# A change to a kernel

A Trainium2 kernel in raw Bass. Each change is traced through the code before it is run; then its result is given, and at the end why.

## The inputs

From the reference program:

~~~python
D_MODEL = 1024
BATCH = 1
SEQ = 256
DEPTH = 2
HEAD_DIM = 64
D_MIX = D_MODEL
POOL_WIDTH = D_MIX // 4
POOL_WINDOWS = (2, 4, 8, 16)
POOL_GROUP = POOL_WIDTH // len(POOL_WINDOWS)
MOBA_WIDTH = D_MIX // 4
MOBA_HEADS = MOBA_WIDTH // HEAD_DIM
MOBA_BLOCK = 256
MOBA_TOPK = 3
MOBA_QCHUNK = 32
DIL_WIDTH = D_MIX // 4
DIL_HEADS = DIL_WIDTH // HEAD_DIM
DILATIONS = ((128, 1), (512, 4), (2048, 16))
CONV_WIDTH = D_MIX - POOL_WIDTH - MOBA_WIDTH - DIL_WIDTH
CONV_KERNEL = 31
ROPE_THETA = 500000.0
ROPE_DIMS = HEAD_DIM // 4
D_FF = 2816
RMS_EPS = 1e-6
LN_EPS = 1e-5
NEG_INF = -1e30
OFF_POOL = 0
OFF_MOBA = OFF_POOL + POOL_WIDTH
OFF_DIL = OFF_MOBA + 3 * MOBA_WIDTH
OFF_CONV = OFF_DIL + 3 * DIL_WIDTH
D_IN = OFF_CONV + 2 * CONV_WIDTH
GRID_W = 64
CTX_LEN = 256
EPS = 1e-6
NEG_INF_2 = -1e30
MIX_WIDTH = D_MODEL
A_GROUPS = 4
A_CHUNK = 128
A_WIDTH = MIX_WIDTH // 2
A_GDIM = A_WIDTH // A_GROUPS
B_HEADS = 8
B_WIDTH = MIX_WIDTH - A_WIDTH
B_HDIM = B_WIDTH // B_HEADS
def setup_inputs(seed=0):
    out = dict(first_inputs(seed))
    for name, value in second_inputs(seed + 1).items():
        if name != "x":
            out[name + "_2"] = value
    return out
def setup_inputs(seed=0):
    import zlib
    import numpy as np
    out = dict(_drawn_inputs(seed))
    spreads = {}
    factors = {'conv_b': 6.396,
     'conv_ln_b': 8.0,
     'a_b_s_2': 3.235,
     'a_v_g_2': 5.624,
     'b_rpb_2': 6.343,
     'c_q_g_2': 8.0,
     'c_k_g_2': 8.0,
     'conv_b_2': 5.417}
    for name, (base, spread) in spreads.items():
        noise = np.random.default_rng([zlib.crc32(name.encode()), seed]).standard_normal(out[name].shape)
        drawn = base * np.exp(spread * noise) if base else spread * noise
        out[name] = __import__('jax').numpy.asarray(drawn.astype(out[name].dtype))
    for name, factor in factors.items():
        out[name] = (out[name] * factor).astype(out[name].dtype)
    return out
~~~

## The kernel

This version passes the check below. Parts that the changes do not touch are left out, as marked.

~~~python
from contextlib import ExitStack
import numpy as np
import concourse.bass as bass
from concourse import mybir
F = mybir.dt.float32
R = mybir.dt.float32r
I32 = mybir.dt.int32
ACT = mybir.ActivationFunctionType
ALU = mybir.AluOpType
AX = mybir.AxisListType.X
MUL, ADD, SUB = ALU.mult, ALU.add, ALU.subtract
DEPTH = 2
NF = 22
SLOTS = 3
# ... lines 15 to 22 left out
    at, out = 0, {}
# ... lines 24 to 29 left out
        self.sem, self.step, self.count, self.at, self.known = sem, step, 0, {}, False
    def tick(self, key):
        self.count += self.step
        self.also(key)
        return self.sem, self.step
# ... lines 35 to 50 left out
def weight_order():
    out = []
    for l in range(DEPTH):
        for f in ("ffn1", "ffn2"):
# ... lines 55 to 57 left out
            if f == "ffn1":
                out += [("w_in", 9 * l + j) for j in (7, 8, 0, 4, 5, 6, 1, 2, 3)]
                out += [("w_out", 4 * l + j) for j in range(4)]
    for l in range(DEPTH):
# ... lines 62 to 71 left out
def program(nc, a, out):
    with ExitStack() as ctx:
        def sb(name, shape, dt=F):
            return ctx.enter_context(nc.sbuf_tensor("s_" + name, shape, dt))
        raw = sb("raw", [128, SLOTS, 2048])
        wh = sb("wh", [128, SLOTS, 2048], R)
        wl = sb("wl", [128, SLOTS, 2048], R)
# ... lines 79 to 103 left out
        def signal(name, step=1):
            signals.append(Signal(ctx.enter_context(nc.semaphore("s_" + name)), step))
            return signals[-1]
        vec_in, ca_in, pos_in = (signal(n, 16) for n in ("vec_in", "ca_in", "pos_in"))
        norm_in, x_in = signal("norm_in", 16), [signal(f"x_in{i}", 16) for i in range(2)]
        first_raw = [signal(f"first_raw{i}", 16) for i in range(2)]
        cb_in, ctx_in, out_done = (signal(n, 16) for n in ("cb_in", "ctx_in", "out_done"))
        raw_in = [signal(f"raw_in{i}", 16) for i in range(SLOTS)]
        ada_in = [signal(f"ada_in{i}", 16) for i in range(2)]
        bias_in = [signal(f"bias_in{i}", 16) for i in range(4)]
        product = signal("product")
        w_high, x_high, squared, rooted = (signal(n) for n in ("w_high", "x_high", "squared", "rooted"))
        gated, copied, exped, turned = (signal(n) for n in ("gated", "copied", "exped", "turned"))
# ... lines 117 to 122 stand in the diff
        modulated, angle, centred, mixed = (signal(n) for n in ("modulated", "angle", "centred", "mixed"))
        gain_diag, y_out, shifted_low = (signal(n) for n in ("gain_diag", "y_out", "shifted_low"))
        biased, cleared = (signal(n) for n in ("biased", "cleared"))
        rows_in, rows_summed = signal("rows_in", 16), signal("rows_summed")
        multiplied, folded = signal("multiplied"), signal("folded")
# ... lines 128 to 130 left out
        def one(name):
            i, n = c1_at[name]
            return cb[:, i:i + n]
# ... lines 134 to 139 left out
        def f32(ap):
            return ap.bitcast(F)
        def pair(ap):
            return ap.rearrange("p (a t) -> p a t", t=256)
# ... lines 144 to 152 left out
        unit = {nj: u for u, nj in enumerate(order)}
        four = unit["ffn2_down", 11]
        place, taken_from, given_to, last, now = [], [], {}, {}, -1
        for u, (name, j) in enumerate(order):
            p = min(range(4 if u < four and name != "w_out" else 3), key=lambda n: last.get(n, -1))
            place.append(p)
            taken_from.append(last.get(p))
            now = max(now, last.get(p, -1))
            given_to.setdefault(now, []).append(u)
# ... lines 162 to 167 stand in the diff
            return t[:, place[u], :].rearrange("p (k n) -> p k n", k=8)
        Xt = X[:, 0, :, :].rearrange("p (t k) n -> p t (k n)", t=2)
        Rb = aux[:, 1, 256:512]
# ... lines 171 to 193 left out
        def piece_in(prev, b):
            return resid[prev, b if prev[0] != "mix" else b // 2 * 2 + 1]
        before = {("mix", 0): ("ffn1", 0), ("ffn2", 0): ("mix", 0), ("ffn1", 1): ("ffn2", 0), ("mix", 1): ("ffn1", 1),
                  ("ffn2", 1): ("mix", 1), ("final", 0, 0): ("ffn2", 1)}
        def gain(s, k):
            return v({"mix": "mix_norm"}.get(s[0], s[0] + "_norm"), 8 * s[1] + k)
# ... lines 200 to 206 left out
        U = big[:, 9728:10272].rearrange("p (c t) -> p c t", t=272)
        W1 = big[:, 10272:10816].rearrange("p (c t) -> p c t", t=272)
        W2 = aux[:, :, :].rearrange("p a t -> p (a t)")[:, 0:544].rearrange("p (c t) -> p c t", t=272)
# ... lines 210 to 252 left out
        def bound_product(B, b):
            return (B, "y", b) if B[0] == "m" else (("conv", B[1]), "down", B[2], b)
# ... lines 255 to 278 left out
        def mixer_heads(l):
            heads = []
            for kind in "dm":
                for h in range(4):
                    rb, c = 64 * (h % 2), h // 2
                    mk = pair(one("dilated" if kind == "d" else "causal"))
                    heads.append({
                        "W": (128, 256), "scale": 1.0,
                        "mask": lambda q, mk=mk: [(0, 128 + 128 * q, mk[:, q, 0:128 + 128 * q])],
                        "mask_in": [cb_in["one"]],
# ... lines 289 to 292 left out
                        "qk_in": [roped[("mix", l), "q" + kind], roped[("mix", l), "k" + kind]],
                        "v_in": [copied[("mix", l), "v" + kind]]})
            return Heads(
                ("mix", l), heads,
# ... lines 297 to 327 left out
        def even_heads():
            heads = []
            for h in range(16):
                rb, c, ctx_ = 64 * (h % 2), h % 8 // 2, h // 8
                heads.append({
                    "keys": 256 if ctx_ else 512,
                    "mask": None if ctx_ else lambda q, h=h: pair(bias_at[h % 4])[:, q, :],
# ... lines 335 to 357 left out
                lambda p: out_both(p, 0), (4, 5, 6, 7), (0, 1), (2, 3))
        def sync(sp):
            def load(*which):
# ... lines 361 to 367 stand in the diff
            sp.dma_start(raw[:, 0, 0:1024], first[:, 0:1024]).then_inc(*first_raw[0].tick(0))
            sp.dma_start(X[:, 1, 4:8, :], a["x"][:, 4:8, :]).then_inc(*x_in[1].tick(0))
            sp.dma_start(raw[:, 0, 1024:2048], first[:, 1024:2048]).then_inc(*raw_in[0].tick(0))
            sp.dma_start(ca[:, :], a["c_all"]).then_inc(*ca_in.tick(0))
            sp.dma_start(raw[:, 1, 0:1024], second[:, 0:1024]).then_inc(*first_raw[1].tick(1))
            sp.dma_start(raw[:, 1, 1024:2048], second[:, 1024:2048]).then_inc(*raw_in[1].tick(1))
            load(*order[2:3])
            sp.dma_start(ropes[:, 0, :].bitcast(I32), a["pos"]).then_inc(*pos_in.tick(0))
            load(*order[3:4])
            load(*order[4:7])
            sp.dma_start(ada_buf(0), a["w_ada"][0]).then_inc(*ada_in[0].tick(0))
            load(*order[7:9])
            sp.dma_start(ada_buf(1), a["w_ada"][1]).then_inc(*ada_in[1].tick(1))
            load(*order[9:10])
            sp.dma_start(cb[:, 0:c1_n], a["c_one"]).then_inc(*cb_in.tick("one"))
            second = unit["ffn2_gate", 12] + 3
            load(*order[10:second])
            sp.wait_ge(*product[("mix", 1), "out", 3])
            sp.dma_start(cb[:, 0:c2_n], a["c_two"]).then_inc(*cb_in.tick("two"))
            sp.dma_start(X[:, 1, :, :], a["ctx"]).then_inc(*ctx_in.tick(0))
            wo = unit["w_out_ab", 0]
            load(*order[second:wo + 1])
            sp.wait_ge(*resid["pre", 0, 0, 3])
            for h in range(4):
                sp.dma_start(bias_at[h], a["bias"][h]).then_inc(*bias_in[h].tick(h))
            load(*order[wo + 1:wo + 3])
            for h in range(4, 8):
                sp.wait_ge(*masked["even", h // 2 * 2 - 3, h % 2])
                sp.dma_start(bias_at[h % 4], a["bias"][h]).then_inc(*bias_in[h % 4].tick(h))
            load(*order[wo + 3:])
            for p in range(4):
                sp.wait_ge(*resid["out", p])
                sp.dma_start(out[:, 2 * p:2 * p + 2, :], X[:, 1, 2 * p:2 * p + 2, :]).then_inc(*out_done.tick(p))
            sp.wait_ge(*out_done[3])
        def tensor(pe):
# ... lines 403 to 411 left out
                return mm(o, lh, rh, False, stop)
            def x_cols(k, lo, n):
                return xh[:, k, lo:lo + n], xl[:, k, lo:lo + n]
# ... lines 415 to 421 stand in the diff
                        claim(b)
                steps = [(k, c) for k in range(8) for c in range(2)] if k_major else \
                    [(k, c) for c in range(2) for k in range(8)]
# ... lines 425 to 438 left out
            def halves(u, banks, key, x_waits=None, aside={}):
                pe.wait_ge(*w_low[("first half", u) if u < 2 else u])
# ... lines 441 to 444 left out
                for n, (k, c) in enumerate(steps):
                    if n in aside:
                        aside[n]()
                    if x_waits and c == 0:
# ... lines 449 to 455 stand in the diff
                    if k == 7:
# ... lines 457 to 463 stand in the diff
                else:
                    steps = [(k, i) for i in range(len(tiles)) for k in range(8)]
                for n, (k, i) in enumerate(steps):
# ... lines 467 to 499 left out
            def fill():
# ... lines 501 to 509 left out
                for k in range(8):
                    rows = slice(32 * (k % 4), 32 * (k % 4) + 32)
                    m = mm(ps[7][rows, 256:512], c_strip(k, i), w[:, k, :], i == 0 and k < 4, i == 11 and k >= 4)
                m.then_inc(*product.tick(("fill", f)))
            def row_sums(a):
                pe.wait_ge(*cleared["ones"])
# ... lines 516 to 532 left out
                claim(b)
                mm(ps[b][:, 0:256], const("mean256"), T(t)[:, 0:256], True, True).then_inc(*product.tick((key, "rs")))
                freed[b] = after
            def conv_down(s, l, streams, aside={}):
# ... lines 537 to 543 stand in the diff
                    for i, (f, b) in enumerate(todo):
                        if (n, i) in aside:
                            aside[n, i]()
                        t, h, bank = b % 2, b // 2, 4 * q + b
                        if j + f == 0:
                            claim(bank)
                        at, c = 256 * f + 128 * t, slice(4 * f + 2 * h, 4 * f + 2 * h + 2)
                        m = mm3(pair(ps[bank][:, :]), hh[:, n % 2, at:at + 128], hl[:, n % 2, at:at + 128],
                                wide(wh, u)[:, c, :], wide(wl, u)[:, c, :], j + f == 0, j == 10 and f == 1)
# ... lines 553 to 587 left out
            def turn(s, p):
# ... lines 589 to 591 left out
                pe.wait_ge(*resid[prev, p if prev[0] == "mix" else 2 * (p // 2) + 1])
# ... lines 593 to 610 left out
            def turns_beside(s):
                if s == ("ffn1", 0):
                    return {8: to_tokens}
                if before[s][0] == "mix":
                    return {8: lambda: turn(s, 3)}
                return {4: lambda: turn(s, 2), 5: lambda: turn(s, 3)}
            def down_tokens(s, name, l, then, aside):
                for b in range(4):
                    claim(b)
                def part(n, f, b, start, stop):
                    t, h = b % 2, b // 2
                    u = unit[name, 11 * l + n]
                    at = 256 * f + 128 * t
                    c = slice(4 * f + 2 * h, 4 * f + 2 * h + 2)
# ... lines 625 to 631 stand in the diff
                            aside[n]()
                        if f and 11 + n in SUMS_AT[s]:
                            row_sums(SUMS_AT[s][11 + n])
                        for b in range(4):
# ... lines 636 to 642 stand in the diff
                        turn(then, 0)
                        turn(then, 1)
                    for f in range(2):
                        i = part(10, f, b, False, f == 1)
# ... lines 647 to 725 left out
            def unit_values(A, u):
# ... lines 727 to 731 left out
                at = slice(0, 256) if q is None else slice(128 * q, 128 * q + 128)
# ... lines 733 to 749 left out
            def mixer(l):
                s = ("mix", l)
                H = mixer_heads(l)
                at = mixer_bank
                def project(j, after, x_waits=None, aside={}):
                    b = at["in", j]
                    chunks(unit["w_in", 9 * l + j], [b], [(s, "in", j)], 256, x_waits, x_waits is not None, aside=aside)
# ... lines 757 to 763 left out
                def value(j, n, aside):
                    b = at["in", j]
                    tokens(unit["w_in", 9 * l + j], [b], [(s, "in", j)], (0, 1), aside=aside)
                    freed[b] = copied[s, n]
# ... lines 768 to 774 stand in the diff
                    m.then_inc(*product.tick((s, "pool")))
                    freed[b] = mixed[s, "x", 1]
                def by_token_():
# ... lines 778 to 819 left out
                for j in range(4):
                    b = at["out", j]
                    tokens(unit["w_out", 4 * l + j], [b], [(s, "out", j)], (0, 1), None if j else [[w] for w in mix_in],
# ... lines 823 to 1027 left out
        def scalar(act):
            def high(u):
                act.wait_ge(*raw_in[u % SLOTS][u])
                if taken_from[u] is not None:
                    act.wait_ge(*product["unit", taken_from[u]])
                act.activation(wide(wh, u), raw[:, u % SLOTS, :].rearrange("p (k n) -> p k n", k=8),
                               ACT.Copy).then_inc(*w_high.tick(u))
# ... lines 1035 to 1082 left out
            def high_half(u, i):
                act.wait_ge(*(raw_in[u] if i else first_raw[u])[u])
                act.activation(wh[:, u, 1024 * i:1024 * i + 1024], raw[:, u, 1024 * i:1024 * i + 1024],
                               ACT.Copy).then_inc(*w_high.tick(u if i else ("first half", u)))
            def enter_first(s):
# ... lines 1088 to 1106 left out
                act.wait_ge(*cleared["strips"])
# ... lines 1108 to 1300 left out
            def ctx_squares():
# ... lines 1302 to 1307 left out
                for b in range(4):
                    if b == 3:
                        act.wait_ge(*summed[C, 1])
                    act.activation(pair(T((3, 4, 5, 4)[b])), stream(b, 1), ACT.Square).then_inc(*squared.tick((C, b)))
# ... lines 1312 to 1361 left out
            def even():
# ... lines 1363 to 1374 left out
                for j in (2, 3):
                    for n in range(2):
                        act.wait_ge(*product["even", "va", j, n])
                        act.activation(VA[:, 2 * n:2 * n + 2, 256 * (j - 2):256 * (j - 2) + 256],
                                       pair(ps[{0: 4, 1: 0}[n] + j - 2][:, :]), ACT.Gelu_apprx_tanh).then_inc(
# ... lines 1380 to 1494 left out
            def odd():
# ... lines 1496 to 1526 left out
                copy("k0", 0, 6, "k_g", ("odd", "k raw", 0))
                copy("k1", 1, 7, "k_g", ("odd", "k raw", 1))
# ... lines 1529 to 1551 left out
                for n in range(2):
                    act.wait_ge(*product["odd", "v", n])
                    act.activation(Vo[:, 2 * n:2 * n + 2, :], pair(ps[2 + n][:, :]), ACT.Copy).then_inc(
# ... lines 1555 to 1576 left out
            enter(("mix", 0))
# ... lines 1578 to 1581 left out
            enter(("mix", 1))
# ... lines 1583 to 1608 left out
            for p in range(4):
                act.wait_ge(*product["out x", p])
                act.activation(X[:, 1, 2 * p:2 * p + 2, :], pair(ps[4 + p][:, :]), ACT.Copy).then_inc(
                    *copied.tick(("out x", p)))
        def vector(dve):
            def low_part(u):
                dve.wait_ge(*w_high[u])
                dve.tensor_tensor(wide(wl, u), raw[:, u % SLOTS, :].rearrange("p (k n) -> p k n", k=8), f32(wide(wh, u)),
# ... lines 1617 to 1623 stand in the diff
                    dve.wait_ge(summed.sem, summed.count)
                dve.tensor_tensor(acc, acc, t, ADD).then_inc(*summed.tick((key, b)))
            def diagonal(key, R_, t):
                dve.wait_ge(*rooted[key])
# ... lines 1628 to 1632 left out
            def x_low_parts(s, p):
                for c in range(2):
                    dve.wait_ge(*x_high[s, p])
                    dve.scalar_tensor_tensor(out=xl[:, 2 * p + c, 0:256], in0=ps[p][:, 256 * c:256 * c + 256],
                                             scalar=gain(s, 2 * p + c), in1=f32(xh[:, 2 * p + c, 0:256]), op0=MUL,
                                             op1=SUB).then_inc(*x_low.tick((s, "x", 2 * p + c)))
            def residual(s, b):
                dve.wait_ge(*product[s, "down", b])
                dve.scalar_tensor_tensor(out=piece(b), in0=ps[b][:, :], scalar=Rh[:, b % 2:b % 2 + 1], in1=piece(b),
                                         op0=MUL, op1=ADD).then_inc(*resid.tick((s, b)))
            def sums(s):
                dve.wait_ge(*squared[s, 3])
                dve.tensor_tensor(ss, sq[:, 0:2], sq[:, 2:4], ADD).then_inc(*summed.tick(s))
# ... lines 1646 to 1667 left out
            def low_half(u, i):
                at = slice(1024 * i, 1024 * i + 1024)
                dve.wait_ge(*w_high[u if i else ("first half", u)])
                dve.tensor_tensor(wl[:, u, at], raw[:, u, at], f32(wh[:, u, at]), SUB).then_inc(
                    *w_low.tick(u if i else ("first half", u)))
            def enter_first(s):
                for i in range(2):
                    for k in range(4 * i, 4 * i + 4):
                        dve.wait_ge(*x_high[s, k])
                        dve.scalar_tensor_tensor(out=xl[:, k, 0:256], in0=X[:, 1, k, :], scalar=gain(s, k),
                                                 in1=f32(xh[:, k, 0:256]), op0=MUL, op1=SUB).then_inc(
# ... lines 1679 to 1686 left out
                low_part(2)
                low_part(3)
            def hid_low(s, n, hid, j, q):
                dve.wait_ge(*x_high[s, "h", n])
                dve.tensor_tensor(pair(hl[:, n % 2, :]), hid[:, 2 * j:2 * j + 2, 256 * q:256 * q + 256],
                                  f32(pair(hh[:, n % 2, :])), SUB).then_inc(*x_low.tick((s, "h", n)))
            def add_up(s, part, j, i, t):
                for c, b in enumerate(ffn_banks[(2 * j + i) % 3]):
                    dve.wait_ge(*product[s, part, j, c])
                    dve.tensor_reduce(t[:, 256 * c:256 * c + 256], ps[b][:, :].rearrange("p (s t) -> p t s", s=2), AX,
                                      ADD).then_inc(*added.tick((s, part, j, c)))
            def ffn(tag, l, aside={}, beside_down={}):
                s = (tag, l)
                hid = big[:, 0:NF * 256].rearrange("p (c t) -> p c t", t=256)
                for j in range(11):
# ... lines 1702 to 1712 left out
                    dve.tensor_tensor(pair(T(j % 2)), pair(T(j % 2)), both(Rb), MUL).then_inc(*normed.tick((s, "g", j)))
# ... lines 1714 to 1717 left out
                    dve.tensor_tensor(hid[:, 2 * j:2 * j + 2, :], pair(T(j % 2)), pair(T(2 + j % 2)), MUL).then_inc(
# ... lines 1719 to 1753 left out
            def rope_pair(x, m, t, b, dst, cos, sin, t2, final):
                dve.wait_ge(*product[m])
                dve.tensor_tensor(pair(t2), pair(ps[b][:, :]), both(sin), MUL).then_inc(*roped.tick((*x, "sin")))
                dve.tensor_tensor(pair(dst), pair(t), both(cos), MUL).then_inc(*roped.tick((*x, "cos")))
                dve.wait_ge(*roped[(*x, "cos")])
                dve.tensor_tensor(dst, dst, t2, ADD).then_inc(*roped.tick(final))
# ... lines 1760 to 1797 left out
            def out_low(H, p):
                high, low = H.out_at(p)
                dve.wait_ge(*x_high[H.name, "o", p])
                dve.tensor_tensor(low, ps[H.obank[p % len(H.obank)]][:, 0:256], f32(high), SUB).then_inc(*x_low.tick((H.name, "o", p)))
            def unit_maxima(A, u):
                for i, hd in A.pair_of(u):
                    S, parts = ps[A.bank(u, i)], A.parts(u)
                    dve.wait_ge(*product[A.name, "s", u, i])
                    if hd["mask"]:
                        for w in hd["mask_in"]:
                            dve.wait_ge(*w)
                        dve.tensor_tensor(S[:, 0:256], S[:, 0:256], hd["mask"](parts[0][0]), ADD).then_inc(
# ... lines 1810 to 1834 left out
            def mixer(l):
                s = ("mix", l)
# ... lines 1837 to 1840 left out
                dve.tensor_tensor(hc[:, :, 30:286], pair(ps[at["in", 7]][:, :]), both(Rb), MUL).then_inc(
                    *mixed.tick((s, "a")))
                low_after(unit["w_in", 9 * l + 7])
                dve.wait_ge(*product[s, "in", 8])
                dve.tensor_tensor(pair(T(4)), pair(ps[at["in", 8]][:, :]), both(Rb), MUL).then_inc(*mixed.tick((s, "g")))
# ... lines 1846 to 1848 left out
                low_after(unit["w_in", 9 * l + 8])
                dve.wait_ge(*product[s, "in", 0])
                if l:
                    dve.wait_ge(*product[("mix", 0), "pool"])
                dve.tensor_tensor(U[:, :, 16:272], pair(ps[at["in", 0]][:, :]), both(Rb), MUL).then_inc(
# ... lines 1854 to 1856 left out
                dve.tensor_tensor(hc[:, :, 30:286], hc[:, :, 30:286], pair(T(4)), MUL).then_inc(*mixed.tick((s, "h")))
                low_after(unit["w_in", 9 * l])
                taps = [(k, c) for k in range(31) for c in range(2)]
                def conv(n):
                    for k, c in taps[:n]:
                        wk = v("conv_w", 62 * l + 2 * k + c)
                        src = hc[:, c, k:k + 256]
                        if k == 0:
                            dve.wait_ge(*mixed[s, "h"])
                            dve.wait_ge(*cleared["hc", l])
                            i = dve.tensor_scalar(yc[:, c, :], src, wk, v("conv_b", 2 * l + c), MUL, ADD)
                        else:
                            dve.wait_ge(*tapped[s, k - 1, c])
                            i = dve.scalar_tensor_tensor(out=yc[:, c, :], in0=src, scalar=wk, in1=yc[:, c, :], op0=MUL,
                                                         op1=ADD)
                        i.then_inc(*tapped.tick((s, k, c)))
                    del taps[:n]
# ... lines 1874 to 1908 stand in the diff
                    for c in range(2):
                        dve.wait_ge(*x_high[s, "x", 1])
                        dve.scalar_tensor_tensor(out=mix_at(c)[1], in0=ps[at["pool"]][:, 256 * c:256 * c + 256],
                                                 scalar=v("pool_scale", 2 * l + c), in1=f32(mix_at(c)[0]), op0=MUL,
                                                 op1=SUB).then_inc(*mixed.tick((s, "x", c)))
                conv(8)
                used(4)
                rope("qd", 0)
                conv(5)
                rope("kd", 1)
                used(5)
                conv(6)
# ... lines 1921 to 1927 stand in the diff
                over_sums(H, 1)
                rope("km", 1)
                out_low(H, 0)
                conv(8)
                masks(H, 2)
                conv(3)
# ... lines 1934 to 1937 left out
                conv(7)
                over_sums(H, 3)
                conv(62)
# ... lines 1941 to 1956 left out
                for t in range(2):
                    c = ln_col(t)
                    dve.wait_ge(*centred[s, "r", t])
                    dve.tensor_scalar(T(0)[:, 256 * t:256 * t + 256], ps[at["by token"]][:, 256 * t:256 * t + 256],
                                      c[:, 8:9], c[:, 1:2], SUB, MUL).then_inc(*centred.tick((s, t)))
                used(2)
                for c in range(2):
                    dve.wait_ge(*x_high[s, "x", 6 + c])
                    dve.tensor_tensor(mix_at(6 + c)[1], T(2)[:, 256 * c:256 * c + 256], f32(mix_at(6 + c)[0]),
                                      SUB).then_inc(*mixed.tick((s, "x", 6 + c)))
                used(3)
                s2 = ("ffn2", l)
                for j in range(4):
                    dve.wait_ge(*product[s, "out", j])
                    dve.tensor_tensor(Xt[:, :, 256 * j:256 * j + 256], pair(ps[at["out", j]][:, :]),
                                      Xt[:, :, 256 * j:256 * j + 256], ADD).then_inc(*resid.tick((s, j)))
                    if j < 3:
                        low_after(unit["w_out", 4 * l + j])
# ... lines 1975 to 1978 left out
                low_after(unit["w_out", 4 * l + 3])
            def modulation(l):
                flat = mod[:, l, :, :].rearrange("p c s -> p (c s)")
                dve.wait_ge(*product["columns", 2])
                dve.tensor_tensor(flat, ps[7][:, 96 * l:96 * l + 96], v("b_ada", 96 * l, 96), ADD).then_inc(
                    *modulated.tick((l, "sum")))
                g = v("norm_g", 64 * l, 64).rearrange("p (f k s) -> p f k s", k=8, s=2)
                for n, (c, f) in enumerate(((1, 0), (2, 1), (4, 2), (5, 3))):
                    src = mod[:, l, 8 * c:8 * c + 8, :]
                    dve.wait_ge(*modulated[l, "sum"])
                    if n % 2 == 0:
                        i = dve.scalar_tensor_tensor(out=src, in0=src, scalar=1.0, in1=g[:, f], op0=ADD, op1=MUL)
# ... lines 1991 to 1993 left out
            def spread_low(key, s, p, t):
                dve.wait_ge(*x_high[key, p])
                dve.tensor_tensor(xl[:, 2 * p:2 * p + 2, 256 * s:256 * s + 256], pair(t),
                                  f32(xh[:, 2 * p:2 * p + 2, 256 * s:256 * s + 256]), SUB).then_inc(*x_low.tick((key, p)))
            def spread_norm(key, s, tiles, b, parts=range(4)):
                for p in parts:
# ... lines 2000 to 2002 left out
                    dve.tensor_tensor(pair(T(tiles[p])), stream(p, s), both(ps[b][:, 0:256]), MUL).then_inc(
# ... lines 2004 to 2035 left out
            def bound_sum(B, n):
# ... lines 2037 to 2041 left out
                dve.tensor_reduce(bound(q, ("sum", n)), m, AX, ADD).then_inc(*summed.tick((B, n)))
# ... lines 2043 to 2047 left out
            def bound_resid(B):
                q = B[2]
                bound_over(B, 0)
                for b in range(4):
                    dve.wait_ge(*y_out[B, 3])
                    dve.scalar_tensor_tensor(out=half_of(Xs[q], b), in0=half_of(Ys[q], b),
                                             scalar=bound(q, ("over", 0))[:, b % 2:b % 2 + 1], in1=half_of(Xs[q], b),
                                             op0=MUL, op1=ADD).then_inc(*resid.tick((*B, b)))
# ... lines 2056 to 2063 left out
            def bound_low(B, mods, *ps_):
                q = B[2]
                for p in ps_:
# ... lines 2067 to 2069 left out
                    for c in range(2):
                        A, S = mods(2 * p + c, q)
                        dve.wait_ge(*x_high[norm_of(B), p])
                        dve.tensor_scalar(t[:, 256 * c:256 * c + 256], ps[turn_bank[B][p]][:, 256 * c:256 * c + 256],
                                          A, S, MUL, ADD).then_inc(*shifted_low.tick((norm_of(B), p)))
                    dve.wait_ge(*shifted_low[norm_of(B), p])
                    dve.tensor_tensor(xl[:, 2 * p:2 * p + 2, 256 * q:256 * q + 256], pair(t),
                                      f32(xh[:, 2 * p:2 * p + 2, 256 * q:256 * q + 256]), SUB).then_inc(
# ... lines 2078 to 2082 left out
            def even():
# ... lines 2084 to 2101 left out
                dve.wait_ge(*cb_in["two"])
                for t in range(4):
# ... lines 2104 to 2112 left out
                    dve.tensor_scalar(src, src, c[:, 6:7], c[:, 1:2], SUB, MUL).then_inc(*centred.tick(("even", "y", t)))
# ... lines 2114 to 2117 left out
                for g, b in ((0, 4), (1, 5), (2, 0), (3, 3)):
# ... lines 2119 to 2122 left out
                    dve.tensor_tensor(t.rearrange("p (n i) -> p n i", i=128),
                                      ps[b][:, :].rearrange("p (n i) -> p n i", i=128),
                                      bs[:, g, :].unsqueeze(1).to_broadcast([128, 4, 128]), ADD).then_inc(
# ... lines 2126 to 2130 left out
                for n in range(len(H.units) + 3):
# ... lines 2132 to 2135 left out
                    if 9 <= n < 13:
                        g = n - 9
                        dve.wait_ge(*x_high["even", "x", g])
                        dve.tensor_tensor(xl[:, g, :], Ue[:, g, :], f32(xh[:, g, :]), SUB).then_inc(
# ... lines 2140 to 2164 left out
            def conv_ffn(l, streams, aside, chain):
# ... lines 2166 to 2171 left out
                def sides(i, j, bs):
                    for c, b in enumerate(bs):
                        P3, T3 = pair(ps[b][:, :]), pair(T(conv_tile(ns, i, j, c)))
                        subs = [(c, slice(0, 2))] if ns == 2 else [(n, slice(n, n + 1)) for n in range(2)]
                        for k, sl in subs:
                            f = 132 * l + 22 * i + 2 * j + k
                            dve.wait_ge(*shifted[s, i, j, c, subs[-1][0]])
                            dve.scalar_tensor_tensor(out=T3[:, sl, 1:256], in0=P3[:, sl, 0:255], scalar=v("conv_w_2", f),
                                                     in1=T3[:, sl, 1:256], op0=MUL, op1=ADD).then_inc(
                                                         *tapped.tick((s, i, j, c, "left", k)))
                        for k, sl in subs:
                            f = 132 * l + 88 + 22 * i + 2 * j + k
                            dve.wait_ge(*tapped[s, i, j, c, "left", k])
                            dve.scalar_tensor_tensor(out=T3[:, sl, 0:255], in0=P3[:, sl, 1:256], scalar=v("conv_w_2", f),
                                                     in1=T3[:, sl, 0:255], op0=MUL, op1=ADD).then_inc(
# ... lines 2187 to 2224 left out
            def odd():
# ... lines 2226 to 2257 left out
                def turn_k(n):
# ... lines 2259 to 2263 left out
                    dve.tensor_tensor(Ko[:, n, 0:256], Ko[:, n, 0:256], T(5)[:, at], ADD).then_inc(
# ... lines 2265 to 2268 left out
                scale("k1", 1, 3, ("odd", "k raw", 1))
# ... lines 2270 to 2308 left out
            dve.tensor_reduce(pick[:, :], const("ident").rearrange("p (g j) -> p j g", g=4)[:, 0:24, :], AX, ADD).then_inc(
                *picked.tick(0))
            ffn("ffn1", 0, {2: lambda: (angles(), whole_turns(0.0)), 3: lambda: remainders(1), 5: lambda: whole_turns(0.25), 6: lambda: remainders(0)})
            enter(("mix", 0))
# ... lines 2313 to 2316 left out
            enter(("mix", 1))
# ... lines 2318 to 2352 left out
            for k in range(8):
                at = slice(256 * (k % 2), 256 * (k % 2) + 256)
                dve.wait_ge(*copied["out x", k // 2])
                dve.wait_ge(*product["out y", k // 2])
                dve.scalar_tensor_tensor(out=X[:, 1, k, :], in0=ps[k // 2][:, at], scalar=mcol(1, 5, k, 0),
# ... lines 2358 to 2363 stand in the diff
            def load_rows(f):
                pool.dma_start(rows, a["w_ada"][f].rearrange("p (k n) -> p k n", k=8)).then_inc(*rows_in.tick(f))
            def sum_rows(fs):
                pool.wait_ge(*gated["c"])
                load_rows(fs[0])
                for f in fs:
# ... lines 2370 to 2373 left out
                    for k in (0, 4):
                        pool.wait_ge(*multiplied[f, k + 3])
                        pool.tensor_tensor(rows[:, k:k + 2, :], rows[:, k:k + 2, :], rows[:, k + 2:k + 4, :], ADD).then_inc(
                            *folded.tick((f, k)))
                    pool.wait_ge(*folded[f, 4])
                    pool.tensor_tensor(rows[:, 0:2, :], rows[:, 0:2, :], rows[:, 4:6, :], ADD).then_inc(*folded.tick((f, 8)))
# ... lines 2380 to 2382 left out
                    pool.tensor_tensor(row_sum(f), rows[:, 0, :], rows[:, 1, :], ADD).then_inc(*rows_summed.tick(f))
# ... lines 2384 to 2386 left out
            for l in range(DEPTH):
                pool.wait_ge(*cleared["u", 0] if l else cleared["ones"])
                if l:
                    pool.wait_ge(*product["row sums", 47])
                pool.wait_ge(*x_low[("ffn1", l), "h", 10])
                pool.memset(hc[:, :, 0:30], 0.0).then_inc(*cleared.tick(("hc", l)))
                pool.wait_ge(*cleared["hc", l])
# ... lines 2394 to 2399 stand in the diff
            pool.wait_ge(*cleared["u", 1])
            pool.wait_ge(*cb_in["two"])
            for h in range(8):
# ... lines 2403 to 2405 left out
                t = pair(bias_at[h % 4])
                pool.tensor_tensor(t, t, both(two("near")), ADD).then_inc(*biased.tick(h))
# ... lines 2408 to 2417 left out
_NAMES = ["x", "positions", "ffn1_norm", "ffn1_gate", "ffn1_up", "ffn1_down", "mix_norm", "w_in", "pool_w",
          "pool_scale", "conv_w", "conv_b", "conv_ln_g", "conv_ln_b", "w_out", "ffn2_norm", "ffn2_gate", "ffn2_up",
# ... lines 2420 to 2422 left out
def _constants():
# ... lines 2424 to 2432 left out
    same = np.arange(128)[:, None] // 64 == np.arange(128)[None, :] // 64
# ... lines 2434 to 2441 left out
    seen = k <= q
# ... lines 2443 to 2449 left out
    cnt = np.zeros((128, 2, 256))
    for g in range(4):
        cnt[64 * (g % 2):64 * (g % 2) + 64, g // 2] = 1.0 / np.minimum(t, wnd[g])
    c_one = [by_query(causal), by_query(dilated), cnt.reshape(128, 512)]
# ... lines 2454 to 2462 left out
    return c_all.astype(np.float32), [m.astype(np.float32) for m in c_one], [m.astype(np.float32) for m in c_two]
def _layout(i):
    def wide(w):
        w = w.reshape(-1, 8, 128, w.shape[-1] // 256, 256)
        return np.ascontiguousarray(w.transpose(0, 3, 2, 1, 4)).reshape(-1, 128, 2048)
# ... lines 2468 to 2477 left out
    for l in range(2):
        for g in range(4):
            r = slice(64 * (g % 2), 64 * (g % 2) + 64)
# ... lines 2481 to 2527 left out
~~~

## The check

Each version is built for the chip and then run in the instruction-level simulator with its race detector on. The run must end, and the outputs must be finite and agree with the reference within bounds. A version can fail by a data race, a semaphore race, a deadlock, NaN or inf, wrong values, a read of memory that it has not written, or a refusal by the build. The simulator fills memory that was never written with NaN and refuses most reads of bytes that still belong to an earlier tile.

## Change 1, to the kernel above

~~~diff
--- before.py
+++ after.py
@@ -117,6 +117,7 @@
         half, shifted, gain_row, table = (signal(n) for n in ("half", "shifted", "gain_row", "table"))
         evened = signal("evened")
         w_low, x_low, summed, scaled = (signal(n) for n in ("w_low", "x_low", "summed", "scaled"))
+        w_low_pool, windowed = signal("w_low_pool"), signal("windowed")
         normed, hidden, resid, tapped = (signal(n) for n in ("normed", "hidden", "resid", "tapped"))
         added, picked = signal("added"), signal("picked")
         roped, masked, row_max, divided = (signal(n) for n in ("roped", "masked", "row_max", "divided"))
@@ -162,6 +163,10 @@
             last[p] = u
             if name == "w_out":
                 last[3] = u
+        pool_lows = {l: [unit["w_in", 9 * l + 2], unit["w_in", 9 * l + 3], unit["w_out", 4 * l]] for l in range(DEPTH)}
+        lows_on_pool = pool_lows[0] + pool_lows[1]
+        def lowered(u):
+            return (w_low_pool if u in lows_on_pool else w_low)[u]
         def wide(t, u):
             if place[u] == 3:
                 return (xh if t is wh else xl)[:, :, 256:512]
@@ -361,7 +366,7 @@
                 for name, j in which:
                     u = unit[name, j]
                     if u >= SLOTS:
-                        sp.wait_ge(*w_low[u - SLOTS])
+                        sp.wait_ge(*lowered(u - SLOTS))
                     sp.dma_start(raw[:, u % SLOTS, :], a[name][j]).then_inc(*raw_in[u % SLOTS].tick(u))
             first, second = a[order[0][0]][order[0][1]], a[order[1][0]][order[1][1]]
             sp.dma_start(X[:, 1, 0:4, :], a["x"][:, 0:4, :]).then_inc(*x_in[0].tick(0))
@@ -415,7 +420,7 @@
             def w_cols(u, k, lo, n):
                 return wide(wh, u)[:, k, lo:lo + n], wide(wl, u)[:, k, lo:lo + n]
             def chunks(u, banks, keys, N, x_waits=None, k_major=False, lo=0, aside={}, at=None, last=True):
-                pe.wait_ge(*w_low[u])
+                pe.wait_ge(*lowered(u))
                 one_bank = len(banks) == 1
                 for b in banks:
                     if at is None or at[1]:
@@ -449,7 +454,7 @@
                         for w in x_waits[k]:
                             pe.wait_ge(*w)
                     if u < 2 and n == 8:
-                        pe.wait_ge(*w_low[u])
+                        pe.wait_ge(*lowered(u))
                     W, L = w_cols(u, k, 128 * c, 128)
                     mm(pair(ps[banks[c]][:, :]), W, xx[:, :, k, 0:256], k == 0, k == 7)
                     m = mm(ps[banks[c]][:, 256:512], L, xh[:, k, 0:256], False, k == 7)
@@ -457,7 +462,7 @@
                         m.then_inc(*product.tick((*key, c)))
                 product.also(("unit", u))
             def tokens(u, banks, keys, tiles, x_waits=None, together=False, aside={}, last=True, source=None):
-                pe.wait_ge(*w_low[u])
+                pe.wait_ge(*lowered(u))
                 if together:
                     claim(banks[0])
                     steps = [(k, i) for k in range(8) for i in range(2)]
@@ -537,7 +542,7 @@
                 steps = [(j, q) for j in range(9) for q in streams] + [(j, q) for q in streams for j in (9, 10)]
                 for n, (j, q) in enumerate(steps):
                     u = unit["w_down", 11 * l + j]
-                    pe.wait_ge(*w_low[u])
+                    pe.wait_ge(*lowered(u))
                     pe.wait_ge(*x_low[s, "h", n])
                     todo = [(f, b) for b in range(4) for f in range(2)] if j == 10 else \
                         [(f, b) for f in range(2) for b in range(4)]
@@ -625,7 +630,7 @@
                     return mm3(pair(ps[b][:, :]), hh[:, n % 2, at:at + 128], hl[:, n % 2, at:at + 128],
                                wide(wh, u)[:, c, :], wide(wl, u)[:, c, :], start, stop)
                 for n in range(10):
-                    pe.wait_ge(*w_low[unit[name, 11 * l + n]])
+                    pe.wait_ge(*lowered(unit[name, 11 * l + n]))
                     pe.wait_ge(*x_low[s, "h", n])
                     for f in range(2):
                         if f and n in aside:
@@ -636,7 +641,7 @@
                             i = part(n, f, b, n + f == 0, False)
                     i.then_inc(*product.tick((s, "h", n)))
                     product.also(("unit", unit[name, 11 * l + n]))
-                pe.wait_ge(*w_low[unit[name, 11 * l + 10]])
+                pe.wait_ge(*lowered(unit[name, 11 * l + 10]))
                 pe.wait_ge(*x_low[s, "h", 10])
                 for b in range(4):
                     if b == 3 and then:
@@ -768,7 +773,7 @@
                 def pool():
                     b = at["pool"]
                     claim(b)
-                    pe.wait_ge(*mixed[s, "window"])
+                    pe.wait_ge(*windowed[s, "window"])
                     pw = one("pool_w").rearrange("p (l c n) -> p l c n", l=2, c=2)
                     for c in range(2):
                         m = mm(ps[b][:, 256 * c:256 * c + 256], pw[:, l, c, :], U[:, c, 16:272], True, True)
@@ -1617,7 +1622,8 @@
                                   SUB).then_inc(*w_low.tick(u))
             def low_after(u):
                 for n in given_to.get(u, ()):
-                    low_part(n)
+                    if n not in lows_on_pool:
+                        low_part(n)
             def add_squares(key, b, acc, t):
                 dve.wait_ge(*squared[key, b])
                 if summed.count:
@@ -1874,35 +1880,6 @@
                 def rope(n, t):
                     dve.wait_ge(*(roped[s, {"kd": "qd", "qm": "kd", "km": "qm"}[n]] if n != "qd" else mixed[s, "sin"]))
                     rope_pair((s, n), (s, "rope", n), T(t), at["rope", n], qk[n], cosR, sinR, T(2), (s, n))
-                def windows():
-                    cnt = pair(one("invcnt"))
-                    a, z = slice(0, 64), slice(64, 128)
-                    dve.wait_ge(*cleared["u", l])
-                    dve.wait_ge(*mixed[s, "u"])
-                    dve.tensor_tensor(W1[:, :, 1:272], U[:, :, 1:272], U[:, :, 0:271], ADD).then_inc(*mixed.tick((s, "w2")))
-                    conv(1)
-                    dve.wait_ge(*mixed[s, "w2"])
-                    dve.tensor_tensor(W2[:, 1, 3:272], W1[:, 1, 3:272], W1[:, 1, 1:270], ADD).then_inc(
-                        *mixed.tick((s, "w4", 1)))
-                    dve.tensor_tensor(W2[z, 0, 3:272], W1[z, 0, 3:272], W1[z, 0, 1:270], ADD).then_inc(
-                        *mixed.tick((s, "w4", 0)))
-                    conv(1)
-                    dve.wait_ge(*mixed[s, "w4", 1])
-                    dve.tensor_tensor(W1[:, 1, 7:272], W2[:, 1, 7:272], W2[:, 1, 3:268], ADD).then_inc(*mixed.tick((s, "w8")))
-                    conv(1)
-                    dve.wait_ge(*mixed[s, "w8"])
-                    dve.tensor_tensor(W2[z, 1, 15:272], W1[z, 1, 15:272], W1[z, 1, 7:264], ADD).then_inc(
-                        *mixed.tick((s, "w16")))
-                    dve.wait_ge(*cb_in["one"])
-                    dve.tensor_tensor(W1[a, :, 16:272], W1[a, :, 16:272], cnt[a], MUL).then_inc(*mixed.tick((s, "mean", 0)))
-                    dve.wait_ge(*mixed[s, "w4", 0])
-                    dve.wait_ge(*mixed[s, "w16"])
-                    dve.tensor_tensor(W1[z, :, 16:272], W2[z, :, 16:272], cnt[z], MUL).then_inc(*mixed.tick((s, "mean", 1)))
-                    conv(1)
-                    dve.wait_ge(*mixed[s, "mean", 0])
-                    dve.wait_ge(*mixed[s, "mean", 1])
-                    dve.tensor_tensor(U[:, :, 16:272], W1[:, :, 16:272], U[:, :, 16:272], SUB).then_inc(
-                        *mixed.tick((s, "window")))
                 def used(j):
                     low_after(unit["w_in", 9 * l + j])
                 def pool_low():
@@ -1921,7 +1898,7 @@
                 masks(H, 0)
                 used(6)
                 over_sums(H, 0)
-                windows()
+                conv(4)
                 rope("qm", 0)
                 masks(H, 1)
                 conv(3)
@@ -2358,6 +2335,28 @@
                                          in1=X[:, 1, k, :], op0=MUL, op1=ADD).then_inc(
                                              *resid.tick(("out", k // 2)))
         def gpsimd(pool):
+            def windows(l):
+                s = ("mix", l)
+                cnt = pair(one("invcnt"))
+                a, z = slice(0, 64), slice(64, 128)
+                pool.wait_ge(*cleared["u", l])
+                pool.wait_ge(*mixed[s, "u"])
+                pool.tensor_tensor(W1[:, :, 1:272], U[:, :, 1:272], U[:, :, 0:271], ADD).then_inc(*windowed.tick((s, "w2")))
+                pool.wait_ge(*windowed[s, "w2"])
+                pool.tensor_tensor(W2[:, :, 3:272], W1[:, :, 3:272], W1[:, :, 1:270], ADD).then_inc(*windowed.tick((s, "w4")))
+                pool.wait_ge(*windowed[s, "w4"])
+                pool.tensor_tensor(W1[:, 1, 7:272], W2[:, 1, 7:272], W2[:, 1, 3:268], ADD).then_inc(*windowed.tick((s, "w8")))
+                pool.wait_ge(*windowed[s, "w8"])
+                pool.tensor_tensor(W2[:, 1, 15:272], W1[:, 1, 15:272], W1[:, 1, 7:264], ADD).then_inc(
+                    *windowed.tick((s, "w16")))
+                pool.wait_ge(*cb_in["one"])
+                pool.wait_ge(*windowed[s, "w16"])
+                pool.tensor_tensor(W1[a, :, 16:272], W1[a, :, 16:272], cnt[a], MUL).then_inc(*windowed.tick((s, "mean", 0)))
+                pool.wait_ge(*windowed[s, "mean", 0])
+                pool.tensor_tensor(W1[z, :, 16:272], W2[z, :, 16:272], cnt[z], MUL).then_inc(*windowed.tick((s, "mean", 1)))
+                pool.wait_ge(*windowed[s, "mean", 1])
+                pool.tensor_tensor(U[:, :, 16:272], W1[:, :, 16:272], U[:, :, 16:272], SUB).then_inc(
+                    *windowed.tick((s, "window")))
             pool.memset(strips, 0.0).then_inc(*cleared.tick("strips"))
             pool.wait_ge(*cleared["strips"])
             pool.memset(strips[:, 307:308], 1.0).then_inc(*cleared.tick("ones"))
@@ -2394,6 +2393,11 @@
                 if l:
                     pool.wait_ge(*product[("mix", 0), "pool"])
                 pool.memset(U[:, :, 0:16], 0.0).then_inc(*cleared.tick(("u", l)))
+                windows(l)
+                for u in pool_lows[l]:
+                    pool.wait_ge(*w_high[u])
+                    pool.tensor_tensor(wide(wl, u), raw[:, u % SLOTS, :].rearrange("p (k n) -> p k n", k=8), f32(wide(wh, u)),
+                                       SUB).then_inc(*w_low_pool.tick(u))
                 if l == 0:
                     pool.wait_ge(*product[("mix", 0), "t", 7, 1])
                     sum_rows(range(36, 48))
~~~

### Trace

**Step 1. The hunks.**
- Signals: `w_low_pool` and `windowed` are added, step 1 each.
- `pool_lows`: six units (`w_in` 9l+2, `w_in` 9l+3 and `w_out` 4l for both layers). `lowered(u)` picks the semaphore.
- `sync` load: the wait before overwriting a `raw` slot uses `lowered(u - SLOTS)`.
- `chunks`, `halves`, `tokens`, `conv_down`, `down_tokens`: PE waits through `lowered`.
- PE `pool()`: waits `windowed[s, "window"]` instead of `mixed`.
- `low_after`: skips the six units.
- DVE `windows()` goes; its call becomes `conv(4)`.
- Pool gets `windows(l)` on `U`, `W1`, `W2`, `cb`, then three subtractions into `wide(wl, u)`.

**Step 2. Names and keys.**
Does any wait still name a key that nobody ticks? The six units tick `w_low_pool` only. The loops for `w_in` go through `chunks` and `tokens`, for `w_out` through `tokens`, all converted. The wait left in `halves` at its head, `w_low[("first half", u) if u < 2 else u]`, belongs to the two-bank path with x as the moving operand; the printed mixer calls never reach it, as `project` and `value` use the other two. `mixed[s, "window"]` had PE as its printed waiter, and that line moved. The inner keys ("w2", "w4", ...) were waited on only inside the removed block as far as is printed. `lowered` is defined before the engine functions and after `unit`. Resolved.

**Step 3. Window arithmetic.**
`U[:, :, 0:16]` is zero and 16:272 holds data. Op 1 writes W1 1:272 from U 1:272 and 0:271: sums of 2. Op 2 writes W2 3:272 from W1 3:272 and 1:270: sums of 4, both c and all partitions. Op 3 writes W1[:,1,7:272] from W2 7:272 and 3:268: sums of 8. Op 4 writes W2[:,1,15:272] from W1 15:272 and 7:264: sums of 16.

The result takes W1 on partitions 0-63: c=0 is window 2, c=1 is window 8. It takes W2 on 64-127: c=0 is window 4, c=1 is window 16. `cnt` places group g at `64 * (g % 2)` and g//2, so windows 2, 4, 8, 16 match. Every column read was written before: W1 from 1, W2 from 3, and W1 c=1 from 7. No NaN enters.

**Step 4. Hazards within Pool.**
The Trainium skill's GPSIMD page says consecutive Pool instructions are no barrier between cores, so each dependence is checked for a wait. W2 reads W1: wait "w2". Op 3 overwrites W1 that op 2 reads: wait "w4". Op 4 overwrites W2 that op 3 read: wait "w8". Mean 0 overwrites W1 that op 4 read: wait "w16". Mean 1 waits "mean", 0, and reads W2 whose "w4" and "w16" lie earlier on the same count. The last op waits "mean", 1, and all earlier counts with it. One engine ticks `windowed`, and each op waits for its predecessor, so the values have one meaning. Closed.

**Step 5. Edges to other engines.**
`U` is written by DVE under `mixed[s, "u"]`, which Pool waits for; the memset is `cleared["u", l]`, also waited. PE reads U after "window". For l=1, DVE waits `product[("mix", 0), "pool"]` and so does Pool before its memset, so W1 and W2 of layer 0 are finished. `cb_in["one"]` is waited for on Pool before `cnt`, and PE's `pool_w` read inherits it through "window". `cb` is overwritten after `product[("mix", 1), "out", 3]`, later than PE's pool product. The DVE waits removed with the block (`cleared["u", l]`, `cb_in["one"]`) guarded operands that moved too; `conv` keeps `cleared["hc", l]` and `masks` has `mask_in`.

**Step 6. Is `W2` free this early?**
W2 is flat `aux` 0:544, and `Rb = aux[:, 1, 256:512]`. If the second axis is 512 wide, Rb is 768:1024, clear of W2. Formerly W2 was written after `over_sums(H, 0)`, in DVE order; now it may be written right after `mixed[s, "u"]` and the first Pool add. The gate multiply `hc[:, :, 30:286], pair(T(4))` comes after "u" on DVE, so Pool can write W2 beside it. If `T(4)` lies in `aux`, that is an unordered access. The definition of `T` is in left-out lines, so this is not shown. The same holds for W2's new bytes, partitions 0-63 at columns 3-271, and for later `aux` users. This suspicion stays open, without a printed line that makes it a fault.

**Step 7. W1 the same way.**
W1 is `big` 10272:10816. `hid` ends at 5632. U is 9728:10272 and does not overlap W1. `hc` and `yc` definitions are unseen, but U was already filled at that moment next to them. No printed overlap.

**Step 8. The moved subtractions.**
For `w_in` 9l+2: Pool waits `w_high[u]`. ACT's `high(u)` waited `raw_in` and `product["unit", taken_from[u]]` before its write, so the raw bytes have landed, `wh` is written, and PE is done with the old `wl` in that place. That covers place 3, where `wl` means `xl[:, :, 256:512]`. SP refills the raw slot only after `lowered(u - SLOTS)`: unit U+10 (`w_out` 1) waits for U+7 (`w_in` 2), U+11 for U+8, U+12 for U+9, all three on Pool. PE waits `lowered` before reading. Later writers of the same `wl` place come after the unit's product.

Operands are SBUF fp32 with an fp32r output, no PSUM, as Pool requires. The Trainium skill does not say more about fp32r on this engine; DVE wrote the same type.

**Step 9. Deadlock.**
Pool in layer 0: x_low h 10, memsets, windows (needs "u", which DVE issues before any rope), then w_high of U+7, U+8, U+9. `w_high` needs ACT to pass earlier work; ACT's pooled output needs PE `pool()`, which needs "window", already issued before the subtractions. U+9's raw load waits for U+6 (`w_in` 1), still a DVE low. U+7 and U+8 wait for U+4 and U+5, DVE also. Then `product[("mix", 0), "t", 7, 1]` follows as before. DVE's `used(j)` never waits for the six units itself; `w_out` 1 on DVE needs raw, which needs Pool's U+7. No ring appears.

**Step 10. Convolution taps.**
The removed block called `conv(1)` four times: after w2, after the w4 pair, after w8, after the means. `conv(4)` takes the same taps, and the closing `conv(62)` drains any rest. Each tap waits `tapped[s, k - 1, c]`.

**Step 11. Forecast.**
All printed dependences of the move close. The riskiest new access is Pool's early write of `W2` in `aux`; the printed ordering is `pool.wait_ge(*mixed[s, "u"])` and `windowed[s, "w2"]`, which suffices unless an unseen tile alias such as `T(4)` lies there, in which case a data race would be met first. The forecast is a pass, with that reserve.

Verdict before the run: it passes the check (chance of passing: 62 in 100).

### Result

The version passed the check. It also gave the right result on a Trainium2 chip.

## Why change 1 passed

A near version failed with a data race:

~~~text
RaceCondition: Serialization hazard (Pool instruction with Q7 core 4 reading SBUF partitions 64-79 then Pool instruction with Q7 core 0 reading SBUF partitions 64-79): the earlier instruction is Pool instruction #11 and engine Pool is only synchronized with Pool instructions through #10 when the current instruction issues; two Q7 cores both reading, or both writing, the same 16 SBUF partitions at the same time can corrupt data and hang the Pool engine (seen on trn2 hardware). Make the Pool engine wait for the earlier instruction's completion before it issues the current one.
Earlier instruction:
[cut]
~~~

From that version to this one:

~~~diff
--- before.py
+++ after.py
@@ -2344,19 +2344,15 @@
                 pool.tensor_tensor(W1[:, :, 1:272], U[:, :, 1:272], U[:, :, 0:271], ADD).then_inc(*windowed.tick((s, "w2")))
                 pool.wait_ge(*windowed[s, "w2"])
-                pool.tensor_tensor(W2[:, 1, 3:272], W1[:, 1, 3:272], W1[:, 1, 1:270], ADD).then_inc(
-                    *windowed.tick((s, "w4", 1)))
-                pool.tensor_tensor(W2[z, 0, 3:272], W1[z, 0, 3:272], W1[z, 0, 1:270], ADD).then_inc(
-                    *windowed.tick((s, "w4", 0)))
-                pool.wait_ge(*windowed[s, "w4", 1])
+                pool.tensor_tensor(W2[:, :, 3:272], W1[:, :, 3:272], W1[:, :, 1:270], ADD).then_inc(*windowed.tick((s, "w4")))
+                pool.wait_ge(*windowed[s, "w4"])
                 pool.tensor_tensor(W1[:, 1, 7:272], W2[:, 1, 7:272], W2[:, 1, 3:268], ADD).then_inc(*windowed.tick((s, "w8")))
                 pool.wait_ge(*windowed[s, "w8"])
-                pool.tensor_tensor(W2[z, 1, 15:272], W1[z, 1, 15:272], W1[z, 1, 7:264], ADD).then_inc(
+                pool.tensor_tensor(W2[:, 1, 15:272], W1[:, 1, 15:272], W1[:, 1, 7:264], ADD).then_inc(
                     *windowed.tick((s, "w16")))
                 pool.wait_ge(*cb_in["one"])
+                pool.wait_ge(*windowed[s, "w16"])
                 pool.tensor_tensor(W1[a, :, 16:272], W1[a, :, 16:272], cnt[a], MUL).then_inc(*windowed.tick((s, "mean", 0)))
-                pool.wait_ge(*windowed[s, "w4", 0])
-                pool.wait_ge(*windowed[s, "w16"])
+                pool.wait_ge(*windowed[s, "mean", 0])
                 pool.tensor_tensor(W1[z, :, 16:272], W2[z, :, 16:272], cnt[z], MUL).then_inc(*windowed.tick((s, "mean", 1)))
-                pool.wait_ge(*windowed[s, "mean", 0])
                 pool.wait_ge(*windowed[s, "mean", 1])
                 pool.tensor_tensor(U[:, :, 16:272], W1[:, :, 16:272], U[:, :, 16:272], SUB).then_inc(
~~~

The easiest place to break is `windows(l)` on Pool, where instructions on all partitions and ones on half of them follow each other. By the settled rule, Q7 cores are counted from the start partition of the operand. Partitions 64-79 are read by core 4 in an instruction starting at 0, but by core 0 in one on `z = slice(64, 128)`. The message states the deciding rule: two cores reading, or writing, the same 16 partitions at once is a hazard, so Pool must wait for the earlier instruction. No data dependence is needed.

The near version waits for "w2", issues `W2[:, 1, 3:272]` from `W1[:, 1, ...]`, then `W2[z, 0, 3:272]` from `W1[z, 0, ...]` with no wait between. Core 4 then core 0, on 64-79, synchronized through #10 with #11 pending, fits that pair. The message's instructions are cut, but in the lines that differ this is the only place where an instruction on `z` follows one on all partitions with no wait for it.

This version makes the step one full instruction, `W2[:, :, 3:272]`, and widens "w16" to all partitions. Only the two means are partial, on `a` and `z`. They stand behind `windowed[s, "w16"]` and `windowed[s, "mean", 0]`, and the last subtraction behind `windowed[s, "mean", 1]`. The low-part subtractions that follow take all partitions again, so each core keeps its own 16. The chip run gave the right result for this version; the near version on a chip: not run.

The trace in hindsight. Step 4 decided it: every window instruction waits for its predecessor, which also closes the core hazard. It checked data dependences only; two reads of the same 16 partitions by different cores, the near version's failure, were not considered, so the riskiest point was reached only in part. Step 11 named the early write of `W2` instead.



Step 6 left open whether `T(4)` lies in `aux`; the definition is in left-out lines. The pass shows that the race detector found no unordered access there. Step 7 (`hc`, `yc`) and step 9 (ACT and PE order around the pooled output) also leaned on left-out lines; the run ended without race or deadlock.

To carry over. When elementwise work moves to Pool, compare the start partitions of consecutive instructions as well as their data dependences: if two of them reach the same 16 partitions from different starts, look for a completion wait between them, even where both only read.
